# Ordering of the sliding-window attention constants on the Pool engine, and of the norm broadcast bank against the MLP down products

A Trainium2 kernel in raw Bass, reviewed for correctness before it was run.

## The reference

~~~python
import math
import jax
import jax.numpy as jnp
from jax import lax
import numpy as np
D_MODEL = 1024
BATCH = 1
SEQ = 1024
DEPTH = 2
N_MIXERS = 3
D_FF = 4 * D_MODEL
NORM_EPS = 1e-6
ROPE_THETA = 10000.0
OUT_SCALE = 0.5
RET_HEADS = 4
RET_DK = D_MODEL // RET_HEADS
RET_DV = 2 * RET_DK
RET_QK = RET_HEADS * RET_DK
RET_V = RET_HEADS * RET_DV
RET_CHUNK = 128
SWA_HEADS = 16
SWA_KV_HEADS = 4
SWA_HEAD_DIM = D_MODEL // SWA_HEADS
SWA_GROUP = SWA_HEADS // SWA_KV_HEADS
SWA_WINDOW = 128
GDN_QK_HEADS = 8
GDN_V_HEADS = 16
GDN_HEAD_DIM = 128
GDN_QK = GDN_QK_HEADS * GDN_HEAD_DIM
GDN_V = GDN_V_HEADS * GDN_HEAD_DIM
GDN_CONV_DIM = 2 * GDN_QK + GDN_V
GDN_CONV = 4
GDN_CHUNK = 64
N_RET = (DEPTH + N_MIXERS - 1) // N_MIXERS
N_SWA = (DEPTH + N_MIXERS - 2) // N_MIXERS
N_GDN = (DEPTH + N_MIXERS - 3) // N_MIXERS
kernel_name = "hybrid_retention_swa_gdn_trunk"
def rmsnorm(x, gain):
    xf = x.astype(jnp.float32)
    y = xf * lax.rsqrt(jnp.mean(xf * xf, axis=-1, keepdims=True) + NORM_EPS)
    return (y * gain.astype(jnp.float32)).astype(x.dtype)
def l2norm(x):
    xf = x.astype(jnp.float32)
    return xf * lax.rsqrt(jnp.sum(xf * xf, axis=-1, keepdims=True) + NORM_EPS)
def rope(x, positions):
    d = x.shape[-1]
    inv_freq = ROPE_THETA ** (-jnp.arange(0, d, 2, dtype=jnp.float32) / d)
    ang = positions.astype(jnp.float32)[:, :, None, None] * inv_freq
    cos, sin = jnp.cos(ang), jnp.sin(ang)
    xf = x.astype(jnp.float32)
    x1, x2 = xf[..., : d // 2], xf[..., d // 2:]
    return jnp.concatenate([x1 * cos - x2 * sin, x2 * cos + x1 * sin], axis=-1).astype(x.dtype)
def retention(h, positions, w_in, w_out):
    b, s, _ = h.shape
    c = RET_CHUNK
    n = s // c
    nh = RET_HEADS
    q, k, v, g = jnp.split(h @ w_in, [RET_QK, 2 * RET_QK, 2 * RET_QK + RET_V], axis=-1)
    q = rope(q.reshape(b, s, nh, RET_DK), positions)
    k = rope(k.reshape(b, s, nh, RET_DK), positions)
    def chunks(t):
        return t.astype(jnp.float32).reshape(b, n, c, nh, -1).transpose(0, 3, 1, 2, 4)
    qc = chunks(q)
    kc = chunks(k) * (RET_DK ** -0.5)
    vc = chunks(v.reshape(b, s, nh, RET_DV))
    log_gamma = jnp.log1p(-(2.0 ** (-5.0 - jnp.arange(nh, dtype=jnp.float32))))
    idx = jnp.arange(c, dtype=jnp.float32)
    diff = idx[:, None] - idx[None, :]
    causal = diff >= 0
    dmat = jnp.where(causal, jnp.exp(log_gamma[:, None, None] * jnp.where(causal, diff, 0.0)), 0.0)
    scores = jnp.einsum("bhncd,bhnsd->bhncs", qc, kc) * dmat[None, :, None]
    o_intra = jnp.einsum("bhncs,bhnse->bhnce", scores, vc)
    q_decay = jnp.exp(log_gamma[:, None] * (idx + 1.0))[None, :, :, None]
    k_decay = jnp.exp(log_gamma[:, None] * (c - 1.0 - idx))[None, :, :, None]
    chunk_decay = jnp.exp(log_gamma * c)[None, :, None, None]
    def step(state, inp):
        q_n, k_n, v_n = inp
        o = jnp.einsum("bhcd,bhde->bhce", q_n * q_decay, state)
        state = state * chunk_decay + jnp.einsum("bhcd,bhce->bhde", k_n * k_decay, v_n)
        return state, o
    state0 = jnp.zeros((b, nh, RET_DK, RET_DV), jnp.float32)
    lead = lambda t: jnp.moveaxis(t, 2, 0)
    _, o_cross = lax.scan(step, state0, (lead(qc), lead(kc), lead(vc)))
    o = o_intra + jnp.moveaxis(o_cross, 0, 2)
    o = o.transpose(0, 2, 3, 1, 4).reshape(b, s, nh, RET_DV)
    mu = jnp.mean(o, axis=-1, keepdims=True)
    var = jnp.mean(jnp.square(o - mu), axis=-1, keepdims=True)
    o = (o - mu) * lax.rsqrt(var + NORM_EPS)
    y = o.reshape(b, s, RET_V) * jax.nn.silu(g.astype(jnp.float32))
    return y.astype(h.dtype) @ w_out
def sliding_window_attention(h, positions, w_in, q_gain, k_gain, sinks, w_out):
    b, s, _ = h.shape
    w = SWA_WINDOW
    n = s // w
    dh = SWA_HEAD_DIM
    q, k, v = jnp.split(h @ w_in, [SWA_HEADS * dh, (SWA_HEADS + SWA_KV_HEADS) * dh], axis=-1)
    q = rope(rmsnorm(q.reshape(b, s, SWA_HEADS, dh), q_gain), positions)
    k = rope(rmsnorm(k.reshape(b, s, SWA_KV_HEADS, dh), k_gain), positions)
    qb = q.reshape(b, n, w, SWA_KV_HEADS, SWA_GROUP, dh)
    def with_prev(t):
        tb = t.reshape(b, n, w, SWA_KV_HEADS, dh)
        prev = jnp.pad(tb[:, :-1], ((0, 0), (1, 0), (0, 0), (0, 0), (0, 0)))
        return jnp.concatenate([prev, tb], axis=2)
    kb = with_prev(k)
    vb = with_prev(v.reshape(b, s, SWA_KV_HEADS, dh))
    scores = jnp.einsum("bnqkgd,bnskd->bnkgqs", qb, kb).astype(jnp.float32) * (dh ** -0.5)
    qpos = w + jnp.arange(w)
    kpos = jnp.arange(2 * w)
    rel = qpos[:, None] - kpos[None, :]
    band = (rel >= 0) & (rel < w)
    has_prev = (jnp.arange(n)[:, None, None] > 0) | (kpos[None, None, :] >= w)
    mask = (band[None] & has_prev)[None, :, None, None]
    scores = jnp.where(mask, scores, -jnp.inf)
    sink = jnp.broadcast_to(
        sinks.astype(jnp.float32).reshape(SWA_KV_HEADS, SWA_GROUP)[None, None, :, :, None, None],
        scores.shape[:-1] + (1,))
    probs = jax.nn.softmax(jnp.concatenate([scores, sink], axis=-1), axis=-1)[..., :-1]
    o = jnp.einsum("bnkgqs,bnskd->bnqkgd", probs.astype(vb.dtype), vb)
    return o.reshape(b, s, SWA_HEADS * dh) @ w_out
def causal_depthwise_conv(x, w):
    ch = x.shape[-1]
    return lax.conv_general_dilated(
        x, w[:, None, :].astype(x.dtype), window_strides=(1,), padding=[(GDN_CONV - 1, 0)],
        dimension_numbers=("NWC", "WIO", "NWC"), feature_group_count=ch)
def chunk_gated_delta_rule(q, k, v, g, beta):
    b, s, nh, dk = q.shape
    dv = v.shape[-1]
    c = GDN_CHUNK
    n = s // c
    def chunks(t):
        return t.astype(jnp.float32).reshape(b, n, c, nh, -1).transpose(0, 3, 1, 2, 4)
    q, k, v = chunks(q), chunks(k), chunks(v)
    g = chunks(g[..., None])[..., 0]
    beta = chunks(beta[..., None])[..., 0]
    g = jnp.cumsum(g, axis=-1)
    tril = jnp.tril(jnp.ones((c, c), dtype=bool))
    strict = jnp.tril(jnp.ones((c, c), dtype=bool), -1)
    decay = jnp.exp(jnp.where(tril, g[..., :, None] - g[..., None, :], -jnp.inf))
    k_beta = k * beta[..., None]
    lower = jnp.where(strict, jnp.einsum("bhncd,bhnsd->bhncs", k_beta, k) * decay, 0.0)
    eye = jnp.eye(c, dtype=jnp.float32)
    t_inv = lax.linalg.triangular_solve(lower + eye, jnp.broadcast_to(eye, lower.shape),
                                        left_side=True, lower=True, unit_diagonal=True)
    u = jnp.einsum("bhncs,bhnse->bhnce", t_inv, v * beta[..., None])
    wk = jnp.einsum("bhncs,bhnsd->bhncd", t_inv, k_beta * jnp.exp(g)[..., None])
    attn = jnp.einsum("bhncd,bhnsd->bhncs", q, k) * decay
    q_in = q * jnp.exp(g)[..., None]
    g_last = g[..., -1]
    k_out = k * jnp.exp(g_last[..., None] - g)[..., None]
    def step(state, inp):
        u_n, w_n, q_n, a_n, k_n, gl_n = inp
        v_new = u_n - jnp.einsum("bhcd,bhde->bhce", w_n, state)
        o = jnp.einsum("bhcd,bhde->bhce", q_n, state) + jnp.einsum("bhcs,bhse->bhce", a_n, v_new)
        state = state * jnp.exp(gl_n)[..., None, None] + jnp.einsum("bhcd,bhce->bhde", k_n, v_new)
        return state, o
    lead = lambda t: jnp.moveaxis(t, 2, 0)
    state0 = jnp.zeros((b, nh, dk, dv), jnp.float32)
    _, o = lax.scan(step, state0, (lead(u), lead(wk), lead(q_in), lead(attn), lead(k_out), lead(g_last)))
    return o.transpose(1, 0, 3, 2, 4).reshape(b, s, nh, dv)
def gated_deltanet(h, w_in, conv_w, a_log, dt_bias, out_gain, w_out):
    b, s, _ = h.shape
    dh = GDN_HEAD_DIM
    qkv, z, beta_logit, a = jnp.split(
        h @ w_in, [GDN_CONV_DIM, GDN_CONV_DIM + GDN_V, GDN_CONV_DIM + GDN_V + GDN_V_HEADS], axis=-1)
    qkv = jax.nn.silu(causal_depthwise_conv(qkv, conv_w))
    q, k, v = jnp.split(qkv, [GDN_QK, 2 * GDN_QK], axis=-1)
    rep = GDN_V_HEADS // GDN_QK_HEADS
    q = jnp.repeat(l2norm(q.reshape(b, s, GDN_QK_HEADS, dh)) * (dh ** -0.5), rep, axis=2)
    k = jnp.repeat(l2norm(k.reshape(b, s, GDN_QK_HEADS, dh)), rep, axis=2)
    v = v.reshape(b, s, GDN_V_HEADS, dh)
    beta = jax.nn.sigmoid(beta_logit.astype(jnp.float32))
    g = -jnp.exp(a_log.astype(jnp.float32)) * jax.nn.softplus(a.astype(jnp.float32) + dt_bias.astype(jnp.float32))
    o = chunk_gated_delta_rule(q, k, v, g, beta)
    o = rmsnorm(o, out_gain) * jax.nn.silu(z.reshape(b, s, GDN_V_HEADS, dh).astype(jnp.float32))
    return o.reshape(b, s, GDN_V).astype(h.dtype) @ w_out
def squared_relu_mlp(h, w_up, w_down):
    return jnp.square(jax.nn.relu(h @ w_up)) @ w_down
def setup_inputs(seed: int = 0) -> dict:
    key = jax.random.key(seed)
    ks = jax.random.split(key, 20)
    def normal(k, shape, scale):
        return jax.random.normal(k, shape, jnp.float32) * scale
    def gain(k, shape):
        return 1.0 + 0.1 * jax.random.normal(k, shape, jnp.float32)
    x = normal(ks[0], (BATCH, SEQ, D_MODEL), 1.0)
    offsets = jax.random.randint(ks[1], (BATCH, 1), 0, SEQ, dtype=jnp.int32)
    positions = (offsets + jnp.arange(SEQ, dtype=jnp.int32)[None, :]).astype(jnp.int32)
    norm_mix = gain(ks[2], (DEPTH, D_MODEL))
    norm_mlp = gain(ks[3], (DEPTH, D_MODEL))
    w_up = normal(ks[4], (DEPTH, D_MODEL, D_FF), D_MODEL ** -0.5)
    w_down = normal(ks[5], (DEPTH, D_FF, D_MODEL), OUT_SCALE * D_FF ** -0.5)
    ret_w_in = normal(ks[6], (N_RET, D_MODEL, 2 * RET_QK + 2 * RET_V), D_MODEL ** -0.5)
    ret_w_out = normal(ks[7], (N_RET, RET_V, D_MODEL), OUT_SCALE * RET_V ** -0.5)
    swa_w_in = normal(ks[8], (N_SWA, D_MODEL, (SWA_HEADS + 2 * SWA_KV_HEADS) * SWA_HEAD_DIM), D_MODEL ** -0.5)
    swa_q_gain = gain(ks[9], (N_SWA, SWA_HEAD_DIM))
    swa_k_gain = gain(ks[10], (N_SWA, SWA_HEAD_DIM))
    swa_sinks = normal(ks[11], (N_SWA, SWA_HEADS), 0.5)
    swa_w_out = normal(ks[12], (N_SWA, SWA_HEADS * SWA_HEAD_DIM, D_MODEL), OUT_SCALE * (SWA_HEADS * SWA_HEAD_DIM) ** -0.5)
    gdn_w_in = normal(ks[13], (N_GDN, D_MODEL, GDN_CONV_DIM + GDN_V + 2 * GDN_V_HEADS), D_MODEL ** -0.5)
    gdn_conv_w = normal(ks[14], (N_GDN, GDN_CONV, GDN_CONV_DIM), GDN_CONV ** -0.5)
    gdn_a_log = jnp.log(jax.random.uniform(ks[15], (N_GDN, GDN_V_HEADS), jnp.float32, minval=1.0, maxval=16.0))
    dt = jnp.exp(jax.random.uniform(ks[16], (N_GDN, GDN_V_HEADS), jnp.float32,
                                    minval=math.log(1e-3), maxval=math.log(1e-1)))
    gdn_dt_bias = dt + jnp.log(-jnp.expm1(-dt))
    gdn_out_gain = gain(ks[17], (N_GDN, GDN_HEAD_DIM))
    gdn_w_out = normal(ks[18], (N_GDN, GDN_V, D_MODEL), OUT_SCALE * GDN_V ** -0.5)
    return {
        "x": x, "positions": positions,
        "norm_mix": norm_mix, "norm_mlp": norm_mlp, "w_up": w_up, "w_down": w_down,
        "ret_w_in": ret_w_in, "ret_w_out": ret_w_out,
        "swa_w_in": swa_w_in, "swa_q_gain": swa_q_gain, "swa_k_gain": swa_k_gain,
        "swa_sinks": swa_sinks, "swa_w_out": swa_w_out,
        "gdn_w_in": gdn_w_in, "gdn_conv_w": gdn_conv_w, "gdn_a_log": gdn_a_log,
        "gdn_dt_bias": gdn_dt_bias, "gdn_out_gain": gdn_out_gain, "gdn_w_out": gdn_w_out,
    }
def reference(x, positions, norm_mix, norm_mlp, w_up, w_down, ret_w_in, ret_w_out,
              swa_w_in, swa_q_gain, swa_k_gain, swa_sinks, swa_w_out,
              gdn_w_in, gdn_conv_w, gdn_a_log, gdn_dt_bias, gdn_out_gain, gdn_w_out):
    for i in range(DEPTH):
        m, j = i % N_MIXERS, i // N_MIXERS
        h = rmsnorm(x, norm_mix[i])
        if m == 0:
            y = retention(h, positions, ret_w_in[j], ret_w_out[j])
        elif m == 1:
            y = sliding_window_attention(h, positions, swa_w_in[j], swa_q_gain[j], swa_k_gain[j],
                                         swa_sinks[j], swa_w_out[j])
        else:
            y = gated_deltanet(h, gdn_w_in[j], gdn_conv_w[j], gdn_a_log[j], gdn_dt_bias[j],
                               gdn_out_gain[j], gdn_w_out[j])
        x = x + y.astype(x.dtype)
        h = rmsnorm(x, norm_mlp[i])
        x = x + squared_relu_mlp(h, w_up[i], w_down[i]).astype(x.dtype)
    return x
_drawn_inputs = setup_inputs
def setup_inputs(seed=0):
    import zlib
    import numpy as np
    out = dict(_drawn_inputs(seed))
    spreads = {}
    factors = {'swa_q_gain': 8.0, 'swa_k_gain': 8.0, 'swa_sinks': 200.0}
    for name, (base, spread) in spreads.items():
        noise = np.random.default_rng([zlib.crc32(name.encode()), seed]).standard_normal(out[name].shape)
        drawn = base * np.exp(spread * noise) if base else spread * noise
        out[name] = jnp.asarray(drawn.astype(out[name].dtype))
    for name, factor in factors.items():
        out[name] = (out[name] * factor).astype(out[name].dtype)
    return out
~~~

## The kernel before

This version failed with a data race:

~~~text
RaceCondition: Single-core race (core 0)
READ(qkgain) without proper synchronization with prior op WRITE(qkgain) that updates sw_const to 16, but this READ only waited on sw_const >= 0. The prior op is SDMA packets on HWDGE queue of SP (qSPDynamicHW) engines 0,1,2,3,4,5,6,7,8,9,10,11,12,13,14,15 (#207 on engine 0).
Prior Instruction I-574 :  SP DMACopy wait:S[a_lo_s]>=64 out=[dt.float32@qkgain_set:[[320, 128], [1, 64]]] in=[dt.float32@in_swa_q_gain_set:[[0, 128], [1, 64]]] queue=qSPDynamicHW mode=Copy oob_is_err=True cce_op=AluOpType.bypass single_packet=False ant_dge_precooked=True  update:S[sw_const]+=16
Current Instruction I-8234 :  PL TensorTensor wait:S[sw_raw]>=1 out=[dt.float32@qk_raw_set:[[320, 128], [1, 320]]] in=[dt.float32@qk_raw_set:[[320, 128], [1, 320]], dt.float32@qkgain_set:[[320, 128], [1, 320]]] op=AluOpType.mult  update:S[sw_gain]++1
~~~

Parts that the change does not touch are left out, as marked.

~~~python
import math
from contextlib import ExitStack
import concourse.bass as bass
from concourse import mybir
F32 = mybir.dt.float32
F32R = mybir.dt.float32r
I32 = mybir.dt.int32
ALU = mybir.AluOpType
ACT = mybir.ActivationFunctionType
AX = mybir.AxisListType
P = 128
D = 1024
S = 1024
KT = D // P
TT = S // P
HALF = 512
EPS = 1e-6
D_FF = 4 * D
PIECE = 1024
RING = 4
HEADS = 4
DK = D // HEADS
DV = 2 * DK
CH = P
NCH = S // CH
SW_HEADS = 16
SW_KV = 4
SW_DH = 64
SW_GQ = (SW_HEADS // SW_KV) * SW_DH
SW_COLS = SW_GQ + 2 * SW_DH
SW_NH = SW_GQ // SW_DH + 1
THETA = 10000.0
RET_GROUPS = HEADS * DV // 256
MLP_GROUPS = D_FF // 256
RET_PIECES = 12
SW_PIECES = 8
PC_OUT = RET_PIECES * HEADS
PC_M0 = PC_OUT + 4 * RET_GROUPS
PC_SW = PC_M0 + 4 * MLP_GROUPS
PC_M1 = PC_SW + SW_PIECES * SW_KV
DG_M0 = RET_GROUPS
DG_SW = DG_M0 + MLP_GROUPS
DG_M1 = DG_SW + SW_KV
RSQ = 9
TWO_PI = 2.0 * math.pi
# ... lines 46 to 48 left out
PI_IN = 3.1415925
TILES = 2 * KT
XS = 6
FLAG = 6
NEG = -1e30
ROUND = 12582912.0
def wait(eng, sem, value):
    if isinstance(value, int) and value <= 0:
        return
    eng.wait_ge(sem, value)
def trunk(nc, x_in, positions, norm_mix, norm_mlp, w_up, w_down, ret_in, ret_out, sw_in, q_gain,
          k_gain, sinks, sw_out, c_ident, c_causal, c_mask, c_head, c_freq, c_freq_row, out, y_dram, x_dram):
    ctx = ExitStack()
    with ctx:
        def sb(name, shape, dt=F32, stack=ctx):
            return stack.enter_context(nc.sbuf_tensor(name, shape, dt))
        def sem(name):
            return ctx.enter_context(nc.semaphore(name))
# ... lines 67 to 124 left out
        with ExitStack() as later:
# ... lines 126 to 141 left out
            with ExitStack() as s:
# ... lines 143 to 152 left out
                vp_lo = sb("vp_lo", [P, 9 * SW_DH], F32R, s)
                qkgain = sb("qkgain", [P, SW_NH, SW_DH], F32, s)
                sink_b = sb("sink_b", [P, SW_HEADS], F32, s)
                swmask = sb("swmask", [P, 4, P], F32, s)
                hss = sb("hss", [P, SW_NH], F32, s)
                hvar = sb("hvar", [P, SW_NH], F32, s)
                hrs = sb("hrs", [P, SW_NH], F32, s)
                htmp = sb("htmp", [P, SW_NH], F32, s)
                smax = sb("smax", [P, 4], F32, s)
                nmax = sb("nmax", [P, 4], F32, s)
# ... lines 163 to 166 left out
                rden = sb("rden", [P, 4], F32, s)
                qk_raw = sb("qk_raw", [P, SW_NH, SW_DH], F32, s)
                coss = sb("coss", [P, TT, 32], F32, s)
                sins = sb("sins", [P, TT, 32], F32, s)
# ... lines 171 to 173 left out
        prob = xn[:, 0, :].rearrange("p (h s n) -> p h s n", s=2, n=P)
        nqk = SW_NH * SW_DH
        qkn = scr[:, 0:nqk].rearrange("p (a d) -> p a d", d=SW_DH)
        rope_s = scr[:, nqk:2 * nqk].rearrange("p (a d) -> p a d", d=SW_DH)
# ... lines 178 to 182 left out
        ps = ctx.enter_context(nc.psum_tensor("ps", [P, 8, HALF], F32))
        BU = (4, 5)
        BD = (0, 1, 2, 3)
        BV, BG, BK, BSC, BO, BST, BY = 0, 1, 2, 3, 4, 5, 7
        SA, SB, SS, SP_, SO = 0, 1, 2, 4, 6
        BDS = (7, 1)
        BSTAT = 6
        BRB = (6, 7, None, 2)
# ... lines 191 to 216 left out
        n_rb = sem("n_rb")
        n_rbc = sem("n_rbc")
        tab = sem("tab")
        tab_act = sem("tab_act")
# ... lines 221 to 262 left out
        a_lo_s = sem("a_lo_s")
        sw_const = sem("sw_const")
        sw_zero = sem("sw_zero")
        sw_mask = sem("sw_mask")
# ... lines 267 to 394 left out
                total = ps[:, BSTAT, 0:4]
            dve.tensor_scalar(var[:], total, 1.0 / D, EPS, ALU.mult, ALU.add).then_inc(n_var, 1)
            dve.wait_ge(n_var, 2 * n + half + 1)
            rsqrt(dve, n_rsq, RSQ * (2 * n + half), var[:], rstd[:, n % 2, 4 * half:4 * half + 4], rtmp[:], meanwhile)
        def rb_place(n, half):
            return 2 * (0, 1, None, 2)[n] + half + 1
        def dg_of(n, half):
            return state[:, half, :] if n == 0 else ss_of(half)
        def norm_dg(dve, n, half):
            dve.tensor_tensor(dg_of(n, half).rearrange("p (j n) -> p j n", n=P),
                              ident[:].unsqueeze(1).to_broadcast([P, 4, P]),
                              rstd[:, n % 2, 4 * half:4 * half + 4].unsqueeze(2).to_broadcast([P, 4, P]),
                              ALU.mult).then_inc(n_dg, 1)
        def norm_rb_pe(pe, n, half):
            pe.wait_ge(ones_s, 2 if n == 3 else 1)
            pe.wait_ge(n_dg, rb_place(n, half))
            if n == 3:
                pe.wait_ge(sw_masked, 2 * TT * SW_KV)
            if n and half:
                pe.wait_ge(n_rbc, 2 * (n // 2) + 1)
            pe.matmul(ps[:, BRB[n], :], ones, dg_of(n, half), start=True, stop=True).then_inc(n_rb, 1)
        def norm_rb_act(act, n, half):
            act.wait_ge(n_rb, rb_place(n, half))
            if n == 3 and half == 0:
                act.wait_ge(b_mm, TT * SW_KV)
            act.activation(rb[:, half * HALF:(half + 1) * HALF], ps[:, BRB[n], :], ACT.Copy).then_inc(n_rbc, 1)
        def hT_ready(eng, n, half):
            eng.wait_ge(n_lo, TILES * n + KT * (half + 1))
        def x_transpose_to(pe, t, k, bank, last):
            ins = pe.transpose(ps[:, bank, (t % 4) * P:(t % 4 + 1) * P], xtok[:, t, k * P:(k + 1) * P], ident[:])
            if last:
                ins.then_inc(n_tr, 1)
        def x_transpose(pe, t, k, last):
            x_transpose_to(pe, t, k, k, last)
        def x_bank(m):
            return m if m < KT else 4 + m % 4
        def first_sq(act, t):
            act.wait_ge(x_in_s[t], 16)
            wait(act, n_sq, t)
            act.activation(sq_dump[:], xtok[:, t, :], ACT.Square, accum_out=tok_ss[:, t:t + 1]).then_inc(n_sq, 1)
        def first_hi(act, m):
            k, cols = tile_of(m)
            act.wait_ge(n_tr, m + 1)
            if m == 0:
                act.wait_ge(gT_s, 1)
            act.activation(hT_hi[:, k, cols], ps[:, x_bank(m), :], ACT.Copy, scale=gain(0, k)).then_inc(n_hi, 1)
        def x_slot(m):
            return (yn, y, yT, x_early[:, 0, :], x_early[:, 1, :], x_early[:, 2, :])[m % XS]
        def first_copy(act, m):
            wait(act, x_out_s[m % XS], 16 * (m // XS))
            act.wait_ge(n_lo, m + 1)
            act.activation(x_slot(m), ps[:, x_bank(m), :], ACT.Copy).then_inc(n_x0, 1)
        def first_low(dve, m):
            k, cols = tile_of(m)
            dve.wait_ge(n_hi, m + 1)
            dve.scalar_tensor_tensor(hT_lo[:, k, cols], ps[:, x_bank(m), :], gain(0, k), hT_hi[:, k, cols].bitcast(F32),
                                     ALU.mult, ALU.subtract).then_inc(n_lo, 1)
        def first_out(act, m):
            k, cols = tile_of(m)
            act.wait_ge(n_x0, m + 1)
            act.dma_start(x_dram[k * P:(k + 1) * P, cols], x_slot(m)).then_inc(x_out_s[m % XS], 16)
        def x_out_done(eng):
            for i in range(XS):
                eng.wait_ge(x_out_s[i], 16 * len(range(i, TILES, XS)))
        def load_x(sp, t):
            sp.dma_start(xtok[:, t, :], x_in[0, t * P:(t + 1) * P, :]).then_inc(x_in_s[t], 16)
        def load_xT(sp, k):
            sp.dma_start(xT[:, k, :], x_dram[k * P:(k + 1) * P, :]).then_inc(x_in_s[k], 16)
        def down(pe, g, m, b=0, banks=BD):
            k, cols = tile_of(m)
            nb = len(banks)
            wait(pe, x_add, TILES * g + m + 1 - nb)
            product(pe, ps[:, banks[m % nb], :],
                    [(wd_hi[b][:, j, k * P:(k + 1) * P], wd_lo[b][:, j, k * P:(k + 1) * P],
                      aT_hi[b][:, j, cols], aT_lo[b][:, j, cols]) for j in range(2)]).then_inc(down_mm, 1)
        def add(dve, g, m, banks=BD):
            k, cols = tile_of(m)
            dve.wait_ge(down_mm, TILES * g + m + 1)
            dve.tensor_tensor(xT[:, k, cols], ps[:, banks[m % len(banks)], :], xT[:, k, cols], ALU.add).then_inc(x_add, 1)
        def finish_dve(dve, g, n, between):
            def one(m):
                add(dve, g, m)
                if 4 <= m < 4 + KT:
                    norm_low(dve, n, m - 4)
                between(m)
            for m in range(13):
                one(m)
            norm_rstd(dve, n, 0, [lambda m=m: one(m) for m in range(13, TILES)])
            if n != 2:
                dve.wait_ge(n_rsq, RSQ * (2 * n + 1))
                norm_dg(dve, n, 0)
        def finish_pe(pe, n):
            return lambda m: norm_stat_pe(pe, n, 0) if m == 12 else None
        def second_half_dve(dve, n):
            norm_rstd(dve, n, 1)
            if n != 2:
                dve.wait_ge(n_rsq, RSQ * (2 * n + 2))
                norm_dg(dve, n, 1)
        def mlp_up(pe, u, i, halfway=None):
            half, f = i // 2, i % 2
            wait(pe, relu_s, 4 * u + i - 1)
            product(pe, ps[:, BU[i % 2], :],
                    [(wu_hi[:, k, f * P:(f + 1) * P], wu_lo[:, k, f * P:(f + 1) * P],
                      hT_hi[:, k, half * HALF:(half + 1) * HALF], hT_lo[:, k, half * HALF:(half + 1) * HALF])
                     for k in range(KT)], halfway).then_inc(up_mm, 1)
        def mlp_pe(pe, g, u0, dg0, pc0, n, tile_done):
            pe.wait_ge(w_lo, pc0 + 4 * g + 2)
            if isinstance(g, int) and g == 0:
                hT_ready(pe, n, 0)
                mlp_up(pe, u0 + g, 0, lambda: norm_rb_pe(pe, n, 0))
                norm_stat_pe(pe, n, 1)
                mlp_up(pe, u0 + g, 1)
                hT_ready(pe, n, 1)
                mlp_up(pe, u0 + g, 2, lambda: norm_rb_pe(pe, n, 1))
                mlp_up(pe, u0 + g, 3)
            else:
                for i in range(4):
                    mlp_up(pe, u0 + g, i)
            pe.wait_ge(w_lo, pc0 + 4 * g + 4)
            for m in range(TILES):
                if m % KT == 0:
                    pe.wait_ge(a_lo_s, 4 * (u0 + g) + 2 * (m // KT) + 2)
                down(pe, dg0 + g, m)
                if tile_done:
                    tile_done(m)
        def mlp_sp(sp, layer, g, pc0, up):
            wu = w_up[layer].rearrange("(k p) n -> p k n", p=P)
            wd = w_down[layer].rearrange("(k p) n -> p k n", p=P)
            for j in range(2):
                if up:
                    load_piece(sp, pc0, g, 4, j, wu[:, 4 * j:4 * j + 4, bass.ds(256 * g, 256)], 256)
            for j in range(2):
                if not up:
                    load_piece(sp, pc0, g, 4, 2 + j, wd[:, bass.ds(2 * g + j, 1), :], D)
        def mlp_up_hi(act, g, pc0, js=(0, 1)):
            for j in js:
                split_hi(act, pc0, g, 4, j, wu_hi[:, 4 * j:4 * j + 4, :], 256)
        def mlp_up_lo(dve, g, pc0, js=(0, 1)):
            for j in js:
                split_lo(dve, pc0, g, 4, j, wu_lo[:, 4 * j:4 * j + 4, :], wu_hi[:, 4 * j:4 * j + 4, :], 256)
        def mlp_act(act, g, u0, dg0, pc0, n, after=lambda i: None):
            first = isinstance(g, int) and g == 0
            act.wait_ge(down_mm, TILES * (dg0 + g))
            for j in range(2):
                split_hi(act, pc0, g, 4, 2 + j, wd_hi[0][:, j, :])
            for i in range(4):
                half, f = i // 2, i % 2
                k = 4 * (u0 + g) + i
                if first and f == 0:
                    norm_rb_act(act, n, half)
                act.wait_ge(relu_s, k + 1)
                act.activation(aT_hi[0][:, f, half * HALF:(half + 1) * HALF], relu_t[:, i % 2, :],
                               ACT.Square).then_inc(a_hi_s, 1)
                after(i)
        def mlp_pool(pool, g, u0):
            for i in range(4):
                k = 4 * (u0 + g) + i
                pool.wait_ge(relu_s, k + 1)
                wait(pool, a_lo_s, k - 1)
                pool.tensor_tensor(sqr_t[:, i % 2, :], relu_t[:, i % 2, :], relu_t[:, i % 2, :], ALU.mult).then_inc(sqr_s, 1)
        def relu_dve(dve, u, i):
            k = 4 * u + i
            half = i // 2
            dve.wait_ge(up_mm, k + 1)
            wait(dve, sqr_s, k - 1)
            wait(dve, a_hi_s, k - 1)
            dve.scalar_tensor_tensor(relu_t[:, i % 2, :], ps[:, BU[i % 2], :], 0.0, rb[:, half * HALF:(half + 1) * HALF],
                                     ALU.max, ALU.mult).then_inc(relu_s, 1)
        def a_lo_dve(dve, u, i):
            k = 4 * u + i
            half, f = i // 2, i % 2
            dve.wait_ge(sqr_s, k + 1)
            dve.wait_ge(a_hi_s, k + 1)
            dve.tensor_tensor(aT_lo[0][:, f, half * HALF:(half + 1) * HALF], sqr_t[:, i % 2, :],
                              aT_hi[0][:, f, half * HALF:(half + 1) * HALF].bitcast(F32),
                              ALU.subtract).then_inc(a_lo_s, 1)
        def mlp_dve(dve, g, u0, dg0, pc0, n, adds, after=lambda i: None):
            first = isinstance(g, int) and g == 0
            if first:
                for m in range(KT, KT + 6):
                    norm_low(dve, n, m)
            for i in range(4):
                if first and i % 2 == 0:
                    dve.wait_ge(n_rbc, 2 * (n // 2) + i // 2 + 1)
                relu_dve(dve, u0 + g, i)
                if first and i == 0:
                    for m in range(KT + 6, TILES):
                        norm_low(dve, n, m)
                if i < 2:
                    split_lo(dve, pc0, g, 4, 2 + i, wd_lo[0][:, i, :], wd_hi[0][:, i, :])
                a_lo_dve(dve, u0 + g, i)
                after(i)
                if first and i == 0:
                    second_half_dve(dve, n)
            adds()
        MLP_LAST = MLP_GROUPS - 1
        def mlp_pe_all(pe, u0, dg0, pc0, n, tile_done):
            mlp_pe(pe, 0, u0, dg0, pc0, n, None)
            with pe.Fori(1, MLP_LAST) as g:
                mlp_pe(pe, g, u0, dg0, pc0, n, None)
            mlp_pe(pe, MLP_LAST, u0, dg0, pc0, n, tile_done)
        def mlp_act_all(act, u0, dg0, pc0, n, after_first=lambda: None, after_last=lambda i: None):
            def body(g):
                mlp_act(act, g, u0, dg0, pc0, n)
                act.wait_ge(up_mm, 4 * (u0 + g + 1))
                mlp_up_hi(act, g + 1, pc0)
            body(0)
            after_first()
            with act.Fori(1, MLP_LAST) as g:
                body(g)
            mlp_act(act, MLP_LAST, u0, dg0, pc0, n, after_last)
        def mlp_dve_all(dve, u0, dg0, pc0, n, last_adds, first_more=lambda m: None,
                        after_last=lambda i: None):
            def adds(g, more):
                for m in range(TILES):
                    add(dve, dg0 + g, m)
                    if m == 3:
                        mlp_up_lo(dve, g + 1, pc0)
                    more(m)
            mlp_dve(dve, 0, u0, dg0, pc0, n, lambda: adds(0, first_more))
            with dve.Fori(1, MLP_LAST) as g:
                mlp_dve(dve, g, u0, dg0, pc0, n, lambda: adds(g, lambda m: None))
            mlp_dve(dve, MLP_LAST, u0, dg0, pc0, n, last_adds, after_last)
        def mlp_pool_all(pool, u0):
            mlp_pool(pool, 0, u0)
            with pool.Fori(1, MLP_GROUPS) as g:
                mlp_pool(pool, g, u0)
        def mlp_sp_all(sp, layer, pc0):
            mlp_sp(sp, layer, 0, pc0, True)
            with sp.Fori(0, MLP_LAST) as g:
                mlp_sp(sp, layer, g, pc0, False)
# ... lines 626 to 1043 left out
        def out_act(act, g, b):
            if isinstance(g, int) and g == 0:
                act.wait_ge(g_mm, NCH * HEADS)
            elif isinstance(g, int) and g == 1:
                act.wait_ge(yt_mm, NCH * HEADS)
            else:
# ... lines 1050 to 1072 left out
        KC = SW_HEADS * SW_DH
        VC = KC + SW_KV * SW_DH
# ... lines 1075 to 1110 left out
        def a_pe(pe, g, t):
            i = TT * g + t
            if t == 0:
                pe.wait_ge(w_lo, PC_SW + SW_PIECES * g + 4)
                if isinstance(g, int) and g == 0:
                    pe.wait_ge(x_add, TILES * DG_SW - 3)
            if isinstance(g, int) and g == 0 and t % 4 == 0:
                hT_ready(pe, 2, t // 4)
            wait(pe, sw_vlo, i)
# ... lines 1120 to 1122 left out
        def b_pe(pe, g, t):
            i = TT * g + t
            pe.wait_ge(sw_radd, i + 1)
            wait(pe, sw_qlo, 2 * i)
            wait(pe, x_add, TILES * DG_SW + 2 * max(i - 5, 0) if isinstance(i, int) else TILES * DG_SW + 2 * (i - 5))
            krf = kr[:, :, :].rearrange("p a d -> p (a d)")
            for j in range(2):
# ... lines 1130 to 1148 left out
        def e_pe(pe, g, t):
            i = TT * g + t
            pe.wait_ge(sw_plo, 2 * (i + 1))
            wait(pe, sw_olo, i)
            if isinstance(g, int) and i == 0:
                pe.wait_ge(n_var, 6)
            pairs = []
# ... lines 1156 to 1172 left out
        def sq_act(act, g, t):
# ... lines 1174 to 1176 left out
            wait(act, sw_rsin, i)
            if isinstance(g, int) and i == 0:
                act.wait_ge(a_lo_s, 4 * MLP_GROUPS)
            if isinstance(g, int) and g == 0 and t % 4 == 0:
                act.wait_ge(n_rsq, RSQ * (5 + t // 4))
            act.activation(qkn, ps[:, SA, 0:SW_NH * SW_DH].rearrange("p (a d) -> p a d", d=SW_DH),
                           ACT.Square, scale=rstd[:, 0, t:t + 1]).then_inc(sw_sq, 1)
        def copy_act(act, g, t):
            i = TT * g + t
            act.wait_ge(a_mm, i + 1)
            wait(act, sw_norm, i)
            act.activation(qk_raw[:], ps[:, SA, 0:SW_NH * SW_DH].rearrange("p (a d) -> p a d", d=SW_DH),
                           ACT.Copy, scale=rstd[:, 0, t:t + 1]).then_inc(sw_raw, 1)
            wait(act, e_mm, i - 2)
            act.activation(vp_hi[:, v_cols(t)], ps[:, SA, SW_GQ + SW_DH:SW_COLS],
                           ACT.Copy, scale=rstd[:, 0, t:t + 1]).then_inc(sw_vhi, 1)
        def prob_act(act, g, t):
            i = TT * g + t
            act.wait_ge(sw_den, 2 * (i + 1))
            for hh in (2, 3):
                last = act.activation(prob[:, hh, :, :], prob[:, hh, :, :], ACT.Copy, scale=rden[:, hh:hh + 1])
            last.then_inc(sw_prob, 1)
        def qkT_act(act, g, t):
            i = TT * g + t
            act.wait_ge(b_mm, i + 1)
            wait(act, c_mm, 2 * i)
            tr = ps[:, SB, :].rearrange("p (j n) -> p j n", n=P)
            act.activation(qT_hi[:], tr[:, 0:2, :], ACT.Copy).then_inc(sw_qhi, 1)
            act.activation(kT_hi[:, :, t % 2, :], tr[:, 2:4, :], ACT.Copy).then_inc(sw_qhi, 1)
        def pT_act(act, g, t):
            i = TT * g + t
            for s in range(2):
                act.wait_ge(d_mm, 2 * i + s + 1)
                wait(act, e_mm, i)
                act.activation(pT_hi[:, s, :, :], ps[:, SP_ + s, :].rearrange("p (j n) -> p j n", n=P),
                               ACT.Copy).then_inc(sw_phi, 1)
        def exp_act(act, g, t):
            i = TT * g + t
            act.wait_ge(sw_max, 5 * (i + 1))
            wait(act, sw_den, 2 * i)
            for hh in range(4):
                act.activation(prob[:, hh, :, :], prob[:, hh, :, :], ACT.Exp, bias=nmax[:, hh:hh + 1],
                               accum_out=ssum[:, hh:hh + 1]).then_inc(sw_exp, 1)
            act.activation(esink[:], sdif[:], ACT.Exp).then_inc(sw_exp, 1)
        def oT_act(act, g, t):
            i = TT * g + t
            act.wait_ge(e_mm, i + 1)
            act.wait_ge(down_mm, TILES * (DG_SW + g - (0 if isinstance(g, int) and g == 0 else 1)) +
                        (0 if isinstance(g, int) and g == 0 else KT * (t // 4 + 1)))
            act.activation(aT_hi[0][:, :, t * P:(t + 1) * P], ps[:, SO, 0:2 * P].rearrange("p (j n) -> p j n", n=P),
                           ACT.Copy).then_inc(sw_ohi, 1)
        def qkT_dve(dve, g, t):
            i = TT * g + t
            tr = ps[:, SB, :].rearrange("p (j n) -> p j n", n=P)
            dve.wait_ge(sw_qhi, 2 * i + 2)
            dve.tensor_tensor(qT_lo[:], tr[:, 0:2, :], qT_hi[:].bitcast(F32), ALU.subtract).then_inc(sw_qlo, 1)
            dve.tensor_tensor(kT_lo[:, :, t % 2, :], tr[:, 2:4, :], kT_hi[:, :, t % 2, :].bitcast(F32),
                              ALU.subtract).then_inc(sw_qlo, 1)
        def pT_dve(dve, g, t, s):
            i = TT * g + t
            dve.wait_ge(sw_phi, 2 * i + s + 1)
            dve.tensor_tensor(pT_lo[:, s, :, :], ps[:, SP_ + s, :].rearrange("p (j n) -> p j n", n=P),
                              pT_hi[:, s, :, :].bitcast(F32), ALU.subtract).then_inc(sw_plo, 1)
        def mask_half(dve, g, t, j):
            i = TT * g + t
            b = 2 if t == 0 else (1 if t % 2 else 0)
            if isinstance(g, int) and i == 0 and j == 0:
                dve.wait_ge(sw_mask, 16)
                dve.wait_ge(n_ss, sums(2, 1, KT - 1))
            dve.wait_ge(c_mm, 2 * i + j + 1)
            wait(dve, d_mm, 2 * i)
            mask = swmask[:, b:b + 2, :].rearrange("p s n -> p (s n)").unsqueeze(1).to_broadcast([P, 2, 2 * P])
            dve.scalar_tensor_tensor(prob[:, 2 * j:2 * j + 2, :, :].rearrange("p h s n -> p h (s n)"),
                                     ps[:, SS + j, :].rearrange("p (h n) -> p h n", h=2),
                                     SW_DH ** -0.5, mask, ALU.mult, ALU.add).then_inc(sw_masked, 1)
        def max_dve(dve, g, t, j):
            i = TT * g + t
            dve.wait_ge(sw_masked, 2 * i + j + 1)
            wait(dve, sw_exp, 5 * i)
            dve.tensor_reduce(smax[:, 2 * j:2 * j + 2], prob[:, 2 * j:2 * j + 2, :, :].rearrange("p h s n -> p h (s n)"),
                              axis=AX.X, op=ALU.max).then_inc(sw_max, 1)
        def sink_dve(dve, g, t, step):
            i = TT * g + t
            if step == 0:
                dve.wait_ge(sw_max, 5 * i + 2)
                dve.tensor_tensor(smax[:], smax[:], sink_b[:, bass.ds(4 * g, 4)], ALU.max).then_inc(sw_max, 1)
            else:
                dve.wait_ge(sw_max, 5 * i + 3)
                dve.tensor_scalar(nmax[:], smax[:], -1.0, None, ALU.mult).then_inc(sw_max, 1)
                dve.tensor_tensor(sdif[:], sink_b[:, bass.ds(4 * g, 4)], smax[:], ALU.subtract).then_inc(sw_max, 1)
        def den_dve(dve, g, t):
            i = TT * g + t
            dve.wait_ge(sw_exp, 5 * (i + 1))
            wait(dve, sw_prob, 2 * i)
            dve.tensor_tensor(den[:], ssum[:], esink[:], ALU.add).then_inc(sw_den, 1)
            dve.wait_ge(sw_den, 2 * i + 1)
            dve.reciprocal(rden[:], den[:]).then_inc(sw_den, 1)
        def vlo_dve(dve, g, t):
            i = TT * g + t
            dve.wait_ge(sw_sq, i + 1)
            dve.wait_ge(sw_vhi, i + 1)
            dve.scalar_tensor_tensor(vp_lo[:, v_cols(t)], ps[:, SA, SW_GQ + SW_DH:SW_COLS], rstd[:, 0, t:t + 1],
                                     vp_hi[:, v_cols(t)].bitcast(F32), ALU.mult, ALU.subtract).then_inc(sw_vlo, 1)
        def var_dve(dve, g, t):
            i = TT * g + t
            dve.wait_ge(sw_sq, i + 1)
            dve.tensor_reduce(hss[:], qkn, axis=AX.X, op=ALU.add).then_inc(sw_var, 1)
            dve.wait_ge(sw_var, 2 * i + 1)
            dve.tensor_scalar(hvar[:], hss[:], 1.0 / SW_DH, EPS, ALU.mult, ALU.add).then_inc(sw_var, 1)
        def scale_dve(dve, g, t, meanwhile):
            i = TT * g + t
            dve.wait_ge(sw_var, 2 * i + 2)
            rsqrt(dve, sw_rsq, RSQ * i, hvar[:], hrs[:], htmp[:], meanwhile)
            dve.wait_ge(sw_gain, i + 1)
            dve.tensor_tensor(qkn, qk_raw[:],
                              hrs[:].unsqueeze(2).to_broadcast([P, SW_NH, SW_DH]), ALU.mult).then_inc(sw_norm, 1)
            dve.wait_ge(sw_norm, i + 1)
            wait(dve, sw_radd, i)
            if isinstance(g, int) and i == 0:
                dve.wait_ge(stab_act, 1)
            dve.tensor_tensor(rope_s.rearrange("p a (e d) -> p a e d", e=2), qkn.rearrange("p a (e d) -> p a e d", e=2),
                              sins[:, t, :].unsqueeze(1).unsqueeze(1).to_broadcast([P, SW_NH, 2, SW_DH // 2]),
                              ALU.mult).then_inc(sw_rsin, 1)
        def rope_sw_pool(pool, g, t):
            i = TT * g + t
            h = SW_DH // 2
            nq = SW_NH - 1
            pool.wait_ge(sw_raw, i + 1)
            pool.tensor_tensor(qk_raw[:], qk_raw[:], qkgain[:], ALU.mult).then_inc(sw_gain, 1)
            pool.wait_ge(sw_norm, i + 1)
            wait(pool, b_mm, i)
            if isinstance(g, int) and i == 0:
                pool.wait_ge(stab_act, 2)
            x4 = qkn.rearrange("p a (e d) -> p a e d", e=2)
            q4 = qr.rearrange("p (a e d) -> p a e d", e=2, d=h)
            k3 = kr[:, 1, :].rearrange("p (e d) -> p e d", e=2)
            pool.tensor_tensor(q4, x4[:, 0:nq], coss[:, t, :].unsqueeze(1).unsqueeze(1).to_broadcast([P, nq, 2, h]),
                               ALU.mult)
            pool.tensor_tensor(k3, x4[:, nq], coss[:, t, :].unsqueeze(1).to_broadcast([P, 2, h]),
                               ALU.mult).then_inc(sw_rcos, 1)
            pool.wait_ge(sw_rcos, i + 1)
            pool.wait_ge(sw_rsin, i + 1)
            s4 = rope_s.rearrange("p a (e d) -> p a e d", e=2)
            pool.tensor_tensor(q4[:, :, 0, :], q4[:, :, 0, :], s4[:, 0:nq, 1, :], ALU.subtract)
            pool.tensor_tensor(q4[:, :, 1, :], q4[:, :, 1, :], s4[:, 0:nq, 0, :], ALU.add)
            pool.tensor_tensor(k3[:, 0, :], k3[:, 0, :], s4[:, nq, 1, :], ALU.subtract)
            pool.tensor_tensor(k3[:, 1, :], k3[:, 1, :], s4[:, nq, 0, :], ALU.add).then_inc(sw_radd, 1)
        def prob_dve(dve, g, t):
            i = TT * g + t
            dve.wait_ge(sw_den, 2 * (i + 1))
            half = prob[:, 0:2, :, :].rearrange("p h s n -> p h (s n)")
            dve.tensor_tensor(half, half, rden[:, 0:2].unsqueeze(2).to_broadcast([P, 2, 2 * P]),
                               ALU.mult).then_inc(sw_prob, 1)
        def oT_dve(dve, g, t):
            i = TT * g + t
            dve.wait_ge(sw_ohi, i + 1)
            dve.tensor_tensor(aT_lo[0][:, :, t * P:(t + 1) * P], ps[:, SO, 0:2 * P].rearrange("p (j n) -> p j n", n=P),
                              aT_hi[0][:, :, t * P:(t + 1) * P].bitcast(F32), ALU.subtract).then_inc(sw_olo, 1)
        def drain_pe(pe):
            g = SW_KV - 1
            pe.wait_ge(sw_olo, TT * g + TT)
            for m in range(KT, TILES):
                down(pe, DG_SW + g, m, 0, BDS)
                if m == KT + 3:
                    norm_stat_pe(pe, 3, 0)
        def drain_act(act, s):
            final = TILES * (DG_SW + SW_KV - 1)
            if s == TT - 1:
                act.wait_ge(a_mm, TT * SW_KV)
                for m in range(2):
                    norm_act(act, 3, m, final)
            if s == TT:
                for m in range(2, 4):
                    norm_act(act, 3, m, final)
            if s == TT + 1:
                for m in range(4, KT):
                    norm_act(act, 3, m, final)
                act.wait_ge(e_mm, TT * SW_KV)
                mlp_up_hi(act, 0, PC_M1)
                for m in range(KT, TILES):
                    norm_act(act, 3, m, final)
        def drain_dve(dve, s):
            g = SW_KV - 1
            if s == TT:
                for m in range(2):
                    norm_low(dve, 3, m)
            if s == TT + 1:
                for m in range(KT, TILES - 2):
                    add(dve, DG_SW + g, m, BDS)
                    norm_low(dve, 3, m - 6)
                    if m == KT + 4:
                        mlp_up_lo(dve, 0, PC_M1)
                norm_rstd(dve, 3, 0, [lambda m=m: add(dve, DG_SW + g, m, BDS) for m in range(TILES - 2, TILES)])
                dve.wait_ge(n_rsq, RSQ * 7)
                norm_dg(dve, 3, 0)
        def sw_steps(which, eng):
            def item(g, s, lag):
                if s - lag >= 0:
                    return (g, s - lag)
                if isinstance(g, int) and g == 0:
                    return None
                return (g - 1, s - lag + TT)
            def run(f, g, s, lag):
                it = item(g, s, lag)
                if it and (s - lag < TT):
                    f(eng, *it)
            def step(g, s, last_group):
                begins = isinstance(g, int) and g == 0
                if which == "pe":
                    run(a_pe, g, s, 0)
                    if begins and s == 1:
                        norm_stat_pe(eng, 2, 1)
                    run(b_pe, g, s, 1)
                    run(d_pe, g, s, 2)
                    run(lambda *a: f_pe(*a, 0), g, s, FLAG)
                    run(c_pe, g, s, 1)
                    run(lambda *a: f_pe(*a, 1), g, s, FLAG)
                    run(e_pe, g, s, 2)
                    if last_group and s == TT + 1:
                        drain_pe(eng)
                if which == "act":
                    run(sq_act, g, s, 0)
                    run(qkT_act, g, s, 1)
                    run(copy_act, g, s, 0)
                    run(pT_act, g, s, 2)
                    if s == 4:
                        eng.wait_ge(down_mm, TILES * DG_SW if begins else TILES * (DG_SW + g - 1) + 12)
                        for j in range(4, 6):
                            sw_split_hi(eng, g, j)
                    if s == 6:
                        if not begins:
                            eng.wait_ge(down_mm, TILES * (DG_SW + g))
                        for j in range(6, 8):
                            sw_split_hi(eng, g, j)
                    if s == TT - 1 and not last_group:
                        eng.wait_ge(a_mm, TT * (g + 1))
                        for j in range(4):
                            sw_split_hi(eng, g + 1, j)
                    run(exp_act, g, s, 1)
                    run(oT_act, g, s, 2)
                    run(prob_act, g, s, 1)
                    if last_group:
                        drain_act(eng, s)
# ... lines 1420 to 1483 left out
        def _(sp):
# ... lines 1485 to 1521 left out
            sp.wait_ge(a_lo_s, 4 * MLP_GROUPS)
            for a in range(SW_NH - 1):
                sp.dma_start(qkgain[:, a, :], q_gain[0].partition_broadcast(P)).then_inc(sw_const, 16)
            sp.dma_start(qkgain[:, SW_NH - 1, :], k_gain[0].partition_broadcast(P)).then_inc(sw_const, 16)
            sp.dma_start(sink_b[:], sinks[0].partition_broadcast(P)).then_inc(sw_const, 16)
            sp.dma_start(swmask[:], c_mask).then_inc(sw_mask, 16)
            with sp.Fori(0, SW_KV - 1) as g:
# ... lines 1529 to 1696 left out
_INS = ["x", "positions", "norm_mix", "norm_mlp", "w_up", "w_down", "ret_w_in", "ret_w_out", "swa_w_in",
# ... lines 1698 to 1716 left out
def kernel(**inputs):
# ... lines 1718 to 1725 left out
    for name, a in arrays.items():
        args.append(nc.dram_tensor(name, a.shape, mybir.dt.from_np(a.dtype), kind="ExternalInput").ap())
    out = nc.dram_tensor("out", (1, S, D), F32, kind="ExternalOutput").ap()
    y_dram = nc.dram_tensor("y_dram", (HEADS * DV, S), F32, kind="Internal").ap()
    x_dram = nc.dram_tensor("x_dram", (D, S), F32, kind="Internal").ap()
# ... lines 1731 to 1734 left out
~~~

## The change

The q/k gain multiply runs on Pool, in place on `qk_raw`. Pool's first trip now waits until all the gain and sink DMAs counted by `sw_const` have landed. In the first group of each MLP, PE also waits until ACT has copied both halves of the broadcast rstd out of PSUM before it starts the down products, because one bank serves both uses in the second MLP. Both are one-time waits that leave the arithmetic and the steady-state loops as they were.

~~~diff
--- before.py
+++ after.py
@@ -506,8 +506,9 @@
                 mlp_up(pe, u0 + g, 1)
                 hT_ready(pe, n, 1)
                 mlp_up(pe, u0 + g, 2, lambda: norm_rb_pe(pe, n, 1))
                 mlp_up(pe, u0 + g, 3)
+                pe.wait_ge(n_rbc, 2 * (n // 2) + 2)
             else:
                 for i in range(4):
                     mlp_up(pe, u0 + g, i)
             pe.wait_ge(w_lo, pc0 + 4 * g + 4)
@@ -1300,8 +1301,10 @@
         def rope_sw_pool(pool, g, t):
             i = TT * g + t
             h = SW_DH // 2
             nq = SW_NH - 1
+            if isinstance(g, int) and i == 0:
+                pool.wait_ge(sw_const, 16 * (SW_NH + 1))
             pool.wait_ge(sw_raw, i + 1)
             pool.tensor_tensor(qk_raw[:], qk_raw[:], qkgain[:], ALU.mult).then_inc(sw_gain, 1)
             pool.wait_ge(sw_norm, i + 1)
             wait(pool, b_mm, i)
~~~

## The check

The check is the build for the chip, then a run in the instruction-level simulator with its race detector on. The run must end, and the outputs must be finite and agree with the reference within bounds. The ways it can end:

A. it passes
B. a data race: two accesses to the same memory (SBUF, PSUM or DRAM) that nothing orders, a PSUM bank conflict among them
C. a semaphore race: a wait that different increments can meet, or an increment or clear that is not ordered with a wait and can change what the wait sees
D. deadlock or hang: instructions wait on each other for ever, whether the build finds the cycle, the simulator stops, or the run times out
E. NaN or inf turns up in an output or on the way
F. wrong values: finite, but they differ from the reference by more than the check allows
G. a read of memory that was never written or still holds another tile's data, or an access out of bounds
H. the build refuses the kernel: no space, an operand or instruction that the hardware rules do not allow, or a check of the builder such as low-precision accumulation
I. the chip stops the program with an error

## The review, before the run

**`qkgain` against Pool.** SP issues `SW_NH - 1` = 4 q-gain DMAs, one k-gain DMA and one sink DMA, each adding 16 to `sw_const`, so the total is 96. The new wait is `16 * (SW_NH + 1)` = 16 × 6 = 96. It is the full total, so no partial mix of the six in-flight DMAs can meet it. The race report shows the first qkgain DMA taking the semaphore to 16, so nothing counted before it. `qkgain` is never rewritten, so one wait on the first trip covers later groups in Pool program order.

The guard `isinstance(g, int) and i == 0` matches the existing `stab_act` guard in the same function. It requires group 0 to be peeled on Pool. That driver is not shown, but `begins` in `step` relies on the same peeling.

**`sink_b` against DVE.** `sink_dve` has no `sw_const` wait of its own. `scale_dve` waits `sw_gain >= 1`, which Pool raises after its 96 wait. The scores that lead to `sink_dve` depend on that norm, so the read is ordered transitively. `swmask` has its own semaphore and wait.

**Hang from the Pool wait.** SP's DMAs wait only for `a_lo_s >= 64`, which is all of the first MLP (4 × 16). Nothing in attention feeds that count, so there is no cycle.

**Bank 2 in the second MLP.** `BRB[3]` is 2 and `BD` contains 2. Before the change, PE reached down tile m=2 after `a_lo_s` covered i=0,1, which proves only the half-0 copy. ACT's half-1 read of bank 2 could overlap PE's write. Copies give `n_rbc` 1, 2 for n=1 and 3, 4 for n=3, as DVE's own waits assume. The new value `2 * (n // 2) + 2` is therefore 2 and 4, which closes the overlap. The bank is free of scores first through `sw_masked >= 64` = 2·8·4.

**Hang from the PE wait.** ACT's half-1 copy needs `n_rb`, which PE raises halfway through `mlp_up` 2, before the new wait. That matmul needs `n_dg` from `second_half_dve`, which runs after DVE's i=0 step. ACT also needs the squares for i=0,1, hence `relu_s` 2. None of these needs a down product of this group.

**`qk_raw` cycle.** ACT writes after `sw_norm >= i`, Pool scales after `sw_raw >= i+1`, and DVE reads after `sw_gain >= i+1` and raises `sw_norm`. One buffer, strictly rotated. ACT's `copy_act(i)` follows `qkT_act(i-1)`, which needs PE, Pool and DVE work but nothing that waits for `copy_act(i)`, so there is no circular wait.

**`rope_s` and `qkn`.** DVE waits `sw_radd` before rewriting `rope_s`. `sq_act` shows `sw_rsin`; the matching wait for Pool's cosine reads (`sw_rcos`) must be in the left-out lines.

**PSUM in attention.** In bank 0, ACT's last read raises `sw_vhi`, DVE reads after it, and PE waits `sw_vlo`. Bank 1 passes from ACT to DVE through `sw_qhi`, and PE waits `sw_qlo` and `x_add`. The interleaved down count, 2·(i−5), matches the lag of 6. The drain waits `sw_olo` before bank 6 takes the next statistics. The Trainium skill's PSUM page makes any two-engine overlap on a bank and quadrant an error, reads included, and these handovers avoid it.

**Softmax counters.** `sw_max` rises by 5 per tile, `sw_exp` by 5, and `sw_den` and `sw_prob` by 2; the waits agree.

**Numerics and build.** Only waits were added, so allocation, operands and values do not change. Gain times raw times reciprocal RMS is the reference product in another order.

**Least trust.** The earlier run stopped at the first Pool gain multiply. The rest of attention, the drain and the second MLP are unproven by that run, and part of that code is hidden. Another missing order there would most likely show as a data race.

A 0.74, B 0.13, C 0.02, D 0.04, E 0.01, F 0.03, G 0.02, H 0.01, I 0.00

Forecast: A.

## The result

The version passed the check. It also gave the right result on a Trainium2 chip.

## Why

**`qkgain`, the race of the earlier run.** SP fills it by DMA with `q_gain[0].partition_broadcast(P)` and `k_gain[0].partition_broadcast(P)`. Pool reads it in `pool.tensor_tensor(qk_raw[:], qk_raw[:], qkgain[:], ALU.mult)`. The report shows that read waiting on `S[sw_raw]>=1`; "only waited on sw_const >= 0" means that it did not wait for the DMAs at all. Since the code waits for `i + 1`, that is the trip with i = 0.

In `rope_sw_pool` the only event Pool waited for before that read was ACT's `sw_raw`, and ACT's `copy_act` does not wait for the gain DMAs. The new line is `pool.wait_ge(sw_const, 16 * (SW_NH + 1))`. `SW_NH` is 256 / 64 + 1 = 5, so the value is 96. SP issues four q-gain DMAs, one k-gain DMA and one sink DMA, which is 6 × 16 = 96. The wait therefore asks for every increment shown.

A small slip would have been `16 * SW_NH` = 80, meant as "the five gain DMAs". The sink DMA shares the semaphore. In the Trainium skill's page "DMA: Bandwidth & Descriptors", increments come from engines that finish independently, so an intermediate count does not say which bytes have landed. A value of 112 would never be reached by the six DMAs shown. Neither was run.

One wait is enough because nothing shown writes `qkgain` again and Pool's later trips follow in program order. The run ended, and nothing shown closes a cycle through SP: the wait printed before the DMAs is for `a_lo_s` at `4 * MLP_GROUPS` = 64, which the first MLP supplies.

**`sink_b`.** `sink_dve` reads it without a `sw_const` wait of its own. The first `sink_dve` needs scores, those need `scale_dve`, and `scale_dve` waits `sw_gain`, which Pool raises after the 96. A wait counting only the gain DMAs would have weakened this path too.

**Bank 2 in the second MLP.** `BRB[3]` is 2, and `down` uses `banks[m % nb]` with `BD = (0, 1, 2, 3)`, so tile m = 2 writes bank 2. Before the change PE got there after `a_lo_s` reached `4 * (u0 + g) + 2`, which covers i = 0 and 1. ACT copies half 1 of the broadcast only at its i = 2. Nothing shown held PE's write until that copy was done.

Now `pe.wait_ge(n_rbc, 2 * (n // 2) + 2)` asks for 2 when n = 1 and 4 when n = 3. One less would prove only the half-0 copy. In the first MLP the broadcast bank is 7, which `BD` does not contain, so the wait is not needed there.

**No cycle from that wait.** In PE's code the half-1 broadcast matmul stands first, inside `mlp_up(pe, u0 + g, 2, lambda: norm_rb_pe(pe, n, 1))`. The new wait stands after `mlp_up` 3. ACT's copy needs that matmul and the squares of i = 0 and 1. DVE makes the half-1 diagonal right after its i = 0 work. None of these needs a down product of the group. Placed before `mlp_up` 2, the wait would have stood before the matmul that ACT's copy needs (not run).

**What is not settled.** The two waits came in together, and the earlier run reported only `qkgain`. No run has the first wait without the second, so whether the detector would have flagged bank 2 is not shown. The values 2 and 4 also assume that the n = 0 norm does not raise `n_rbc`. DVE's waits use the same count, but the code that reads the n = 0 broadcast is left out.

## On a chip

The simulator's pass alone leaves open how the real timing of DMAs and engines falls; the Trainium skill's page "PSUM — Partial Sum Buffer" says the chip does not arbitrate when two engines meet in one bank and quadrant but raises an error and can return wrong data. This version also gave the right result on a Trainium2 chip, which settles that run; that other timings are safe rests on the waits in the code.

## The review in hindsight

The forecast was right. The deciding step for the reported race was the count "the total is 96" set against the wait, with the remark that "no partial mix of the six in-flight DMAs can meet it". The second was working out that `a_lo_s` for i = 0 and 1 "proves only the half-0 copy", followed by tracing ACT and DVE far enough to show that the new PE wait needs nothing behind it.

One step rested on an assumption, which it named and which the printed code supports but does not prove: "Copies give `n_rbc` 1, 2 for n=1 and 3, 4 for n=3, as DVE's own waits assume." `norm_rb_act` raises `n_rbc` for any n it is called with, and whether n = 0 uses it is in left-out lines. Had it done so, the value 4 would have been reached before the second MLP and the new wait would order nothing. The pass fits the review's reading but does not isolate it.

The 0.13 left for a data race was a fair reserve, since the earlier run had stopped at the first gain multiply.

## What to carry to other kernels

When several DMAs in flight together share one semaphore, wait for the full total of all of them, and count that total from the issuing code, including transfers the reader does not itself use. After a race report, look for the missing wait on every engine that reads what the DMA wrote, and show for each reader either a wait or a chain of waits. When a PSUM bank has a second use, find the last read of the first use and check that the wait covers that very read, not only an earlier step on the same engine. For each wait added, list what its producer needs, directly or through other engines, and check that none of it stands after the wait in the waiter's own code.
